# A change to a kernel

A Trainium2 kernel in raw Bass. Each change is traced through the code before it is run; then its result is given, and at the end why.

## The inputs

From the reference program:

~~~python
D_MODEL = 1024
BATCH = 1
SEQ = 1024
DEPTH = 1
CHUNK = 64
N_MEM = 256
EPS = 1e-6
GLA_HEADS = 4
GLA_DK = 64
GLA_DV = 128
GLA_WIDTH = GLA_HEADS * GLA_DV
GLA_KW = GLA_HEADS * GLA_DK
GATE_RANK = 16
GATE_TAU = 16.0
SG_WIDTH = D_MODEL - GLA_WIDTH
SG_GROUPS = 4
SG_GROUP_CH = SG_WIDTH // SG_GROUPS
SG_BLOCK = 128
X_HEADS = 4
X_HEAD_DIM = D_MODEL // X_HEADS
D_FF = -(-8 * D_MODEL // (3 * 256)) * 256
OFF_Q = 0
OFF_K = OFF_Q + GLA_KW
OFF_V = OFF_K + GLA_KW
OFF_G = OFF_V + GLA_WIDTH
OFF_A = OFF_G + GLA_WIDTH
OFF_U = OFF_A + GATE_RANK
OFF_SV = OFF_U + SG_WIDTH
D_IN = OFF_SV + SG_WIDTH
kernel_name = "hybrid_gla_gmlp_memxattn_sandwich"
_drawn_inputs = setup_inputs
def setup_inputs(seed: int = 0) -> dict:
    key = jax.random.key(seed)
    ks = jax.random.split(key, 24)
    L = DEPTH
    def w(k, shape, fan_in):
        return jax.random.normal(k, shape, jnp.float32) * (fan_in ** -0.5)
    def gain(k, shape):
        return 1.0 + 0.02 * jax.random.normal(k, shape, jnp.float32)
    def small(k, shape):
        return 0.02 * jax.random.normal(k, shape, jnp.float32)
    return {
        "x": jax.random.normal(ks[0], (BATCH, SEQ, D_MODEL), jnp.float32),
        "mem": jax.random.normal(ks[1], (BATCH, N_MEM, D_MODEL), jnp.float32),
        "norm_mix_pre": gain(ks[2], (L, D_MODEL)),
        "w_in": w(ks[3], (L, D_MODEL, D_IN), D_MODEL),
        "w_gate_up": w(ks[4], (L, GATE_RANK, GLA_KW), GATE_RANK),
        "b_gate": 0.5 + 0.1 * jax.random.normal(ks[5], (L, GLA_KW), jnp.float32),
        "gla_onorm": gain(ks[6], (L, GLA_WIDTH)),
        "sg_ln_g": gain(ks[7], (L, SG_WIDTH)),
        "sg_ln_b": small(ks[8], (L, SG_WIDTH)),
        "w_spatial": 0.5 * w(ks[9], (L, SG_GROUPS, SG_BLOCK, SG_BLOCK), SG_BLOCK),
        "b_spatial": gain(ks[10], (L, SG_GROUPS, SG_BLOCK)),
        "w_out": w(ks[11], (L, GLA_WIDTH + SG_WIDTH, D_MODEL), GLA_WIDTH + SG_WIDTH),
        "norm_mix_post": gain(ks[12], (L, D_MODEL)),
        "norm_x_pre": gain(ks[13], (L, D_MODEL)),
        "norm_mem": gain(ks[14], (L, D_MODEL)),
        "w_xq": w(ks[15], (L, D_MODEL, D_MODEL), D_MODEL),
        "w_xkv": w(ks[16], (L, D_MODEL, 2 * D_MODEL), D_MODEL),
        "w_xo": w(ks[17], (L, D_MODEL, D_MODEL), D_MODEL),
        "norm_x_post": gain(ks[18], (L, D_MODEL)),
        "norm_ffn_pre": gain(ks[19], (L, D_MODEL)),
        "w_ffn_gu": w(ks[20], (L, D_MODEL, 2 * D_FF), D_MODEL),
        "w_ffn_down": w(ks[21], (L, D_FF, D_MODEL), D_FF),
        "norm_ffn_post": gain(ks[22], (L, D_MODEL)),
    }
def setup_inputs(seed=0):
    import zlib
    import numpy as np
    out = dict(_drawn_inputs(seed))
    spreads = {}
    factors = {'gla_onorm': 5.458,
     'sg_ln_g': 8.0,
     'sg_ln_b': 8.0,
     'b_spatial': 5.197,
     'norm_mix_post': 3.613,
     'norm_x_pre': 4.205,
     'norm_mem': 2.992,
     'norm_x_post': 13.821,
     'norm_ffn_pre': 11.247,
     'norm_ffn_post': 22.961}
    for name, (base, spread) in spreads.items():
        noise = np.random.default_rng([zlib.crc32(name.encode()), seed]).standard_normal(out[name].shape)
        drawn = base * np.exp(spread * noise) if base else spread * noise
        out[name] = __import__('jax').numpy.asarray(drawn.astype(out[name].dtype))
    for name, factor in factors.items():
        out[name] = (out[name] * factor).astype(out[name].dtype)
    return out
~~~

## The kernel

This version passes the check below. Parts that the changes do not touch are left out, as marked.

~~~python
from contextlib import ExitStack
import concourse.bass as bass
from concourse import mybir
F32 = mybir.dt.float32
F32R = mybir.dt.float32r
ACT = mybir.ActivationFunctionType
ALU = mybir.AluOpType
AX = mybir.AxisListType
P = 128
EPS = 1e-6
CHUNK = 64
HEADS = 4
# ... lines 13 to 18 left out
def build(nc, x, x_t, mem, mem_t, w_in, w_a, w_gate_up, b_gate, sg_ln_g, sg_ln_b,
# ... lines 20 to 23 left out
    KT, TT, MT = D // P, T // P, NM // P
    CW = 512
# ... lines 26 to 147 left out
    with ctx:
# ... lines 149 to 179 left out
        resid = place("resid", [P, TT, D], F32, at["resid"])
# ... lines 181 to 230 left out
        sums34_hi = place("sums34_hi", [P, KT, CW], F32R, at["w_hi"])
        sums34_lo = place("sums34_lo", [P, KT, CW], F32R, at["w_lo"])
# ... lines 233 to 259 left out
        def a_of(kind, k):
# ... lines 261 to 272 left out
            return sums34_hi[:, o + k, :], sums34_lo[:, o + k, :]
# ... lines 274 to 284 left out
        Z, TR, U, O = 3, 4, 6, 7
        SUF = TR
        def kv_psum(rows, c, pr):
            return ps[rows, (U, TR + 1)[c], pr * P:(pr + 1) * P]
        def o_psum(rows, h):
            return ps[rows, (O, TR)[h % 2], (h // 2) * DV:(h // 2 + 1) * DV]
        def a_psum(t):
            return ps[:, (TR + 1, U)[t % 2], 0:P]
        def z_psum(t):
            return ps[:, (Z, O)[t % 2], 0:KW]
        def sg_psum(t, h):
            return ps[:, (U, O)[t % 2], h * P:(h + 1) * P]
        def x_bank(i):
            return i % 2
        def z_bank(i):
            return 2 + i % 2
        def y_bank(i):
            return 6 + i % 2
        XX, YY = (4, 5, 2, 3), (0, 1, 6, 7)
        def sem(name):
            return ctx.enter_context(nc.semaphore(name))
        raw_landed = [sem(f"raw_landed{i}") for i in range(NRAW_DEEP)]
        gu_landed = [[sem(f"gu_landed{i}{h}") for h in range(2)] for i in range(3)]
        small_landed, part_landed = sem("small_landed"), sem("part_landed")
        gains_landed = sem("gains_landed")
        tok_landed = [sem(f"tok_landed{i}") for i in range(2)]
        x_back = [sem(f"x_back{i}") for i in range(TT)]
        stored, out_stored = [sem(f"stored{i}") for i in range(9)], sem("out_stored")
        consts = sem("consts")
        mem_landed = [sem(f"mem_landed{i}") for i in range(2)]
        mem_hi, mem_hi_dve, mem_lo = sem("mem_hi"), sem("mem_hi_dve"), sem("mem_lo")
        mem_cols_ready, mem_rows_turned, mem_rows_ready = (sem("mem_cols_ready"), sem("mem_rows_turned"),
                                                           sem("mem_rows_ready"))
        xt_landed, xt_hi, xt_lo = [sem(f"xt_landed{k}") for k in range(KT)], sem("xt_hi"), sem("xt_lo")
        ws_landed, ws_ready = sem("ws_landed"), sem("ws_ready")
        hi_split, lo_split = sem("hi_split"), sem("lo_split")
        squared, rstd_ready, xh_ready = sem("squared"), sem("rstd_ready"), sem("xh_ready")
        tr_done, tr_hi, tr_lo, tr_lower = sem("tr_done"), sem("tr_hi"), sem("tr_lo"), sem("tr_lower")
        xh_lower = sem("xh_lower")
        mm_done, free_act, free_dve = sem("mm_done"), sem("free_act"), sem("free_dve")
        kv_hi_done, wa_ready = sem("kv_hi_done"), sem("wa_ready")
        a_read, a_turned, a_ready = sem("a_read"), sem("a_turned"), sem("a_ready")
        z_done, z_read, gate_e, gate_l, loga_ready = (sem("z_done"), sem("z_read"), sem("gate_e"),
                                                      sem("gate_l"), sem("loga_ready"))
        suf_done, suf_read, kdec_ready = sem("suf_done"), sem("suf_read"), sem("kdec_ready")
        u_done, state_ready, o_done, gla_ready = (sem("u_done"), sem("state_ready"), sem("o_done"),
                                                  sem("gla_ready"))
        bn_ready, ln_ready, sg_done, mix_ready = sem("bn_ready"), sem("ln_ready"), sem("sg_done"), sem("mix_ready")
        y_squared, resid_ready = sem("y_squared"), sem("resid_ready")
        top_ready, exp_ready, probs_ready = sem("top_ready"), sem("exp_ready"), sem("probs_ready")
        pre_landed, post_landed = sem("pre_landed"), sem("post_landed")
        x_raw = sem("x_raw")
        s1_sum, s2_sum, s4_sum = sem("s1_sum"), sem("s2_sum"), sem("s4_sum")
        s1_hi, s2_hi, s34_hi = sem("s1_hi"), sem("s2_hi"), sem("s34_hi")
        s1_ready, s2_ready, s34_ready = sem("s1_ready"), sem("s2_ready"), sem("s34_ready")
        ring_hi, ring_lo, prod = sem("ring_hi"), sem("ring_lo"), sem("prod")
        t_done, p1_done, p5_done, u2_done = [sem(f"t_done{i}") for i in range(2)], sem("p1_done"), sem("p5_done"), sem("u2_done")
        g0_done, silu0_done, silu1_done = sem("g0_done"), sem("silu0_done"), sem("silu1_done")
        up0_done, up1_done, h0_done, h1_done = sem("up0_done"), sem("up1_done"), sem("h0_done"), sem("h1_done")
        u2_stored, p5_stored = [sem(f"u2_stored{i}") for i in range(2)], [sem(f"p5_stored{i}") for i in range(3)]
        r_landed, r_stored, s_stored, pool_sums = sem("r_landed"), sem("r_stored"), sem("s_stored"), sem("pool_sums")
        wd_landed, wd_summed, wd_stored = sem("wd_landed"), sem("wd_summed"), sem("wd_stored")
        pair_landed = [sem(f"pair_landed{i}") for i in range(4)]
        c_part, c21_done = {c: sem("part_" + c) for c in ("p1", "p2", "p6", "p5", "p7", "p3")}, sem("c21_done")
        c22_squared = sem("c22_squared")
        scaled_done, final_ready = sem("scaled_done"), sem("final_ready")
        act_own, dve_own, pool_own = sem("act_own"), sem("dve_own"), sem("pool_own")
        def y_first(kind, t):
            return t + 1 + (TT if kind == "o" else 0)
        def wait_mem_hi(eng, k):
            if k in (2, 3):
                eng.wait_ge(mem_hi_dve, k - 1)
            else:
                eng.wait_ge(mem_hi, k + 1 if k < 2 else k - 1)
        def wait_free(eng, n):
            if n >= MM_BANKS:
                who = freed_by(STEPS[n - MM_BANKS])
                eng.wait_ge(free_act if who == "act" else free_dve, free_count(n - MM_BANKS, who))
        def stage_of(m):
            no = stage_no(m)
            if no < 3:
                return stage[:, no, :]
            return stage_a[no - 3][:, :] if no < 6 else stage_b[:, no - 6, :]
        def bank(n, w=CW):
            return ps[:, n % MM_BANKS, 0:w]
        def tr_source(g):
            kind, i = g
            if kind == "mix":
                v = resid[:, i, :]
            elif kind == "probs":
                return [half[:, i, h * P:(h + 1) * P] for h in range(4)] + \
                       [tok[:, i % 2, h * P:(h + 1) * P] for h in range(4)]
            else:
                v = tok[:, i % 2, :]
            return [v[:, k * P:(k + 1) * P] for k in range(KT)]
        def tr_target(g, b, hi):
            kind, i = g
            w = act_hi if hi else act_lo
            o = i * P + b * CHUNK
            return w[:, :, o:o + CHUNK]
        def tr_bank(g, b):
            return ps[:, TR + 2 * TR_PAIR[TRNO[g]] + b, :].rearrange("p (a n) -> p a n", a=KT)
        def piece_gain(p):
            name, _ = CHUNKS[p // 4]
            if name == "wo":
                return pre["gla"] if p % 4 < 2 else None
            return pre["x"] if name == "s" else None
        def split_parts(p):
            g = piece_gain(p)
            c, j = divmod(p, 4)
# ... lines 395 to 409 left out
        def splits_lo(eng, parts):
            for g, r, dst in parts:
                h = dst(w_hi).bitcast(F32)
                if g is None:
                    last = nc.vector.tensor_tensor(dst(w_lo), r, h, ALU.subtract)
                else:
                    last = nc.vector.scalar_tensor_tensor(out=dst(w_lo), in0=r, scalar=g, in1=h,
                                                          op0=ALU.mult, op1=ALU.subtract)
# ... lines 418 to 425 left out
        def _(sp):
# ... lines 427 to 441 left out
                sp.dma_start(raw_buf(p), w[first + 4 * b + j].rearrange(
                    "p (k n) -> p k n", k=2)).then_inc(raw_landed[raw_no(p)], 16)
            def xt_in(k):
                sp.dma_start(xT_raw[:, k, :], x_t[k]).then_inc(xt_landed[k], 16)
            for h in range(2):
                if h == 0:
                    sp.dma_start(mem_first[:, :], mem_t[:, 0:NVEC + 4 * NM]).then_inc(mem_landed[0], 16)
                else:
                    sp.dma_start(memT_raw[:, 4:8, :], mem_t[:, NVEC + 4 * NM:].rearrange(
                        "p (k n) -> p k n", k=4)).then_inc(mem_landed[1], 16)
                piece(h)
            for p in range(2, NPIECE):
                if p in XT_BEFORE:
                    xt_in(XT_BEFORE[p])
                piece(p)
                if p == 32:
                    sp.wait_ge(mm_done, SNO["xv", 1, 3] + 1)
                    sp.dma_start(raw_a[:, :, :], w_a.rearrange("p (k n) -> p k n", k=KT)).then_inc(part_landed, 16)
                    sp.wait_ge(free_dve, free_count(SNO["xq", 1, 7], "dve"))
                    sp.dma_start(wsT[:, :, :], w_spatial).then_inc(ws_landed, 16)
                if p == 4 * CNO[("g", 0)] + 3:
                    for no in range(9):
                        sp.wait_ge(stored[no], 16 * stage_uses(no, 32))
                    sp.dma_start(gain[:, 0:GW], sg_ln_g[0:1, :].broadcast_to([P, GW])).then_inc(gains_landed, 16)
                    sp.dma_start(gain[:, GW:D], sg_ln_b[0:1, :].broadcast_to([P, GW])).then_inc(gains_landed, 16)
                if p == 4 * CNO[("wo", 0)] + 3:
                    sp.wait_ge(ln_ready, TT)
                    sp.dma_start(gain[:, :], norm_mix_post[0:1, :].broadcast_to([P, D])).then_inc(gains_landed, 16)
                c, j = divmod(p, 4)
                if c in (CNO[("wo", 1)], CNO[("s", 0)]):
                    for t in ((2 * j - 2, 2 * j - 1) if c == CNO[("wo", 1)] else (2 * j + 6, 2 * j + 7)):
                        if 0 <= t < TT:
                            sp.wait_ge(tr_done, TRNO["mix", t] + 1)
                            sp.dma_start(resid[:, t, :], xd[t]).then_inc(x_back[t], 16)
                if p == 4 * CNO[("o", 0)] + 3:
                    sp.wait_ge(resid_ready, TT)
                    sp.dma_start(gain[:, :], norm_x_post[0:1, :].broadcast_to([P, D])).then_inc(gains_landed, 16)
            def gu_load(i, half):
                sp.dma_start(wraw[gu_set(i)][half][:, :, :],
                             w_gu[i, half].rearrange("p (a n) -> p a n", a=2)).then_inc(gu_landed[gu_set(i)][half], 16)
            sp.wait_ge(lo_split, splits(NPIECE - 2))
            sp.dma_start(gain_pre[:, :], norm_ffn_pre[0:1, :].broadcast_to([P, D])).then_inc(pre_landed, 16)
            sp.wait_ge(lo_split, splits(NPIECE - 1))
            gu_load(0, 1)
            gu_load(0, 0)
            for t in range(TT):
                if t == TT - 1:
                    sp.wait_ge(s2_ready, 1)
                    gu_load(1, 0)
                    sp.wait_ge(tr_done, TRNO["xn3", TT - 2] + 1)
                    gu_load(1, 1)
                sp.wait_ge(resid_ready, TT + t + 1)
                sp.dma_start(x_dram[t], resid[:, t, :]).then_inc(x_back[t], 16)
            sp.wait_ge(tr_done, TRNO["xn3", TT - 1] + 1)
            gu_load(2, 1)
            sp.wait_ge(s34_ready, 3)
            gu_load(2, 0)
            sp.dma_start(gain_post[:, :], norm_ffn_post[0:1, :].broadcast_to([P, D])).then_inc(post_landed, 16)
            wdk = w_down.rearrange("(h k p) (g n) -> h k p g n", h=2, p=P, g=2)
            for i in range(1, FT):
                sp.wait_ge(ring_lo, PNO["p4", i] + 1)
                for j in (3, 4) if i == 1 else (i + 2,) if 2 < i < FT - 2 else ():
                    gu_load(j, 1)
                    gu_load(j, 0)
                k = i - WD_LAG
                if 0 < k <= FP:
                    sp.wait_ge(wd_summed, 4 * k)
                    for h in range(2):
                        sp.dma_start(wd_dram[k - 1][:, 2 * h:2 * h + 2, :], wdh[h][:, :, :]).then_inc(wd_stored, 16)
                    sp.wait_ge(wd_stored, 32 * k)
                if 0 <= k < FP:
                    for h in range(2):
                        sp.dma_start(wdh[h][:, :, :], wdk[h, k]).then_inc(wd_landed, 16)
            def pair_load(n):
                m = ORDER[n]
                kind, k = DOWN[m // FP], m % FP
                if n < 2:
                    sp.wait_ge(ring_lo, PNO["p4", FT - 2] + 1)
                elif n < 4:
                    sp.wait_ge(ring_lo, PNO["p4", FT - 1] + 1)
                else:
                    sp.wait_ge(ring_lo, NPROD + 2 * (n - 4) + 2)
                a = A_OF[kind]
                if a == "a11":
                    sp.wait_ge(u2_stored[k % 2], 16 * (k // 2 + 1))
                elif a == "a12":
                    sp.wait_ge(u2_stored[(k + FP) % 2], 16 * ((k + FP) // 2 + 1))
                elif a == "a22":
                    sp.wait_ge(p5_stored[(k + FP) % 3], 16 * ((k + FP) // 3 + 1))
                elif a in ("s1", "s3"):
                    sp.wait_ge(r_stored, 32 * (k + 1))
                else:
                    sp.wait_ge(s_stored, 32 * (k + 1))
                sp.dma_start(pairs[n % 4][:, 0, :], h_dram[a][k]).then_inc(pair_landed[n % 4], 16)
                if kind in B_OF:
                    sp.wait_ge(wd_stored, 32 * (k + 1))
                    b = wd_dram[k][:, B_OF[kind], :]
                else:
                    b = wdk[int(kind == "p2" or kind == "p3"), k][:, int(kind == "p3"), :]
                sp.dma_start(pairs[n % 4][:, 1, :], b).then_inc(pair_landed[n % 4], 16)
            for n, m in enumerate(ORDER):
                pair_load(n)
                if m >= PAIRS - FP:
                    continue
                if m == 2 * FP:
                    sp.wait_ge(prod, NPROD + FP)
                    sp.wait_ge(h1_done, FT)
                    sp.wait_ge(pool_sums, 3 * FP)
                    for s, n in ((u2_stored[0], FP), (u2_stored[1], FP), (p5_stored[0], 8), (p5_stored[1], 7),
                                 (p5_stored[2], 7), (r_stored, 2 * FP), (s_stored, 2 * FP), (wd_stored, 2 * FP)):
                        sp.wait_ge(s, 16 * n)
# ... lines 553 to 563 left out
        def _(pool):
# ... lines 565 to 592 left out
                    s = squares(job) - 1
                    if kind == "gla":
                        n = 4
                        link(pool.tensor_scalar(var[:, 0:4], ss[:, s % 2, 0:4], x_eps[:, t:t + 1], None, ALU.add))
                    else:
                        n = 1
                        halves = kind in ("wo_y", "o_y") or kind == "ffn_y" and t >= 4
                        if kind == "ffn_y" and t >= 4:
                            pool.wait_ge(c22_squared, t - 3)
                        other = ssh[:, t:t + 1] if halves else ss[:, s % 2, 1:2]
                        if kind == "o_x" and t in WHOLE:
                            link(pool.tensor_scalar(var[:, 0:1], ss[:, s % 2, 0:1], EPS, None, ALU.add))
                        else:
                            link(pool.tensor_scalar(var[:, 0:1], ss[:, s % 2, 0:1], other, EPS,
                                                    ALU.add, ALU.add))
                j = JNO[job]
                dst = rstd[:, j % 4, 0:n]
                if kind == "mem":
                    dst = mem_rstd[:, t:t + 1]
                elif kind == "x":
                    dst = x_rstd[:, t:t + 1]
                    link(pool.tensor_scalar(x_eps[:, t:t + 1], var[:, 0:1], EPS, None, ALU.mult))
                ins = pool.tensor_tensor(out=dst, in0=var[:, 0:n], in1=mhalf[:, 0:n], op=ALU.pow)
                ins.then_inc(rstd_ready, 1)
                pool.wait_ge(rstd_ready, j + 1)
            def store(n):
                o, r = divmod(n, 16)
                b, r = divmod(r, 8)
                if o:
                    pool.wait_ge(free_act, free_count(SNO["xo", b, r], "act"))
                else:
                    pool.wait_ge(free_dve, free_count(SNO["xq", b, r], "dve"))
                pool.dma_start((o_dram if o else s_dram)[4 * b + r // 2][:, r % 2 * CW:(r % 2 + 1) * CW],
                               stage_of(n)).then_inc(stored[stage_no(n)], 16)
            rstd_of(("mem", 0))
            rstd_of(("mem", 1))
            for r, src in ((0, w_gate_up[0]), (CHUNK, b_gate[0:1, :])):
                pool.dma_start(wg[r:r + src.shape[0], :], src).then_inc(small_landed, 16)
            at_step = {SNO["xo" if n >= 16 else "xq", n % 16 // 8, n % 8]: n for n in range(32)}
            for n in range(len(STEPS)):
                for t in X_SQUARE.get(n, ()):
                    rstd_of(("x", t))
                if n in at_step:
                    store(at_step[n])
            for no in range(9):
                pool.wait_ge(stored[no], 16 * stage_uses(no, 32))
            pool.memset(a_rows[:, :, :], 0.0).then_inc(consts, 1)
            pool.wait_ge(consts, 5)
            pool.memset(a_rows[:, :, CHUNK:CHUNK + 1], 1.0).then_inc(consts, 1)
            pool.wait_ge(consts, 6)
            pool.wait_ge(squared, squares(("x", 7)))
            pool.memset(state[:, 1, 1, :, :], 0.0).then_inc(consts, 1)
# ... lines 645 to 650 stand in the diff
                    pool.wait_ge(h0_done, i + 1)
                    pool.dma_start(h_dram["a11"][i], u2).then_inc(u2_stored[i % 2], 16)
                    pool.wait_ge(h1_done, i + 1)
                    pool.dma_start(h_dram["a21"][i], p5).then_inc(p5_stored[i % 3], 16)
                    continue
                k = i - FP
                pool.wait_ge(u2_stored[k % 2], 16 * (k // 2 + 1))
                pool.wait_ge(p5_stored[k % 3], 16 * (k // 3 + 1))
                if k:
                    pool.wait_ge(r_stored, 32 * k)
                    pool.wait_ge(s_stored, 32 * k)
                pool.dma_start(r11, h_dram["a11"][k]).then_inc(r_landed, 16)
                pool.dma_start(r21, h_dram["a21"][k]).then_inc(r_landed, 16)
                pool.wait_ge(r_landed, 32 * (k + 1))
                link(pool.tensor_tensor(out=r11, in0=r11, in1=r21, op=ALU.subtract))
                pool.dma_start(h_dram["s3"][k], r11).then_inc(r_stored, 16)
                pool.wait_ge(h0_done, i + 1)
                pool.dma_start(h_dram["a12"][k], u2).then_inc(u2_stored[i % 2], 16)
                pool.wait_ge(h1_done, i + 1)
                pool.dma_start(h_dram["a22"][k], p5).then_inc(p5_stored[i % 3], 16)
                pool.tensor_tensor(out=r21, in0=r21, in1=p5, op=ALU.add).then_inc(pool_sums, 1)
                pool.tensor_tensor(out=s2b, in0=p5, in1=r11, op=ALU.subtract).then_inc(pool_sums, 1)
                pool.wait_ge(pool_sums, 3 * k + 2)
                pool.dma_start(h_dram["s1"][k], r21).then_inc(r_stored, 16)
                pool.dma_start(h_dram["s2"][k], s2b).then_inc(s_stored, 16)
                pool.tensor_tensor(out=s4b, in0=u2, in1=s2b, op=ALU.subtract).then_inc(pool_sums, 1)
                pool.wait_ge(pool_sums, 3 * k + 3)
                pool.dma_start(h_dram["s4"][k], s4b).then_inc(s_stored, 16)
            pool.wait_ge(s_stored, 32 * FP)
            pool.wait_ge(r_stored, 32 * FP)
            pool.drain()
            for t in range(TT):
                if t >= 4:
                    pool.wait_ge(final_ready, 2 * (t - 3))
                rstd_of(("ffn_y", t))
        @block.scalar
        def _(act):
            own = [0]
            def link(ins):
                own[0] += 1
                ins.then_inc(act_own, 1)
                act.wait_ge(act_own, own[0])
            memd = mem[0].rearrange("(t p) d -> t p d", p=P)
            xd = x[0].rearrange("(t p) d -> t p d", p=P)
            JUNK = ps[:, Z, :]
            def square(job, parts, junk=JUNK):
                s = squares(job) - 1
                if s >= 2:
                    prev = [j for j in JOBS if j[0] != "ln"][s - 2]
                    act.wait_ge(rstd_ready, JNO[prev] + 1)
                sc = DV ** -0.5 if len(parts) == 4 else D ** -0.5
                for i, p_ in enumerate(parts):
# ... lines 703 to 874 left out
            def sum34_in(t):
# ... lines 876 to 878 left out
                nc.scalar.activation(sums34_hi[:, :, cols], resid[:, t - 4, :].rearrange("p (a n) -> p a n", a=8),
                                     ACT.Copy).then_inc(s34_hi, 1)
# ... lines 881 to 1019 left out
        def _(dve):
# ... lines 1021 to 1048 left out
            def tr_evac(g):
                n = TRNO[g]
                if g[0] == "xn3":
# ... lines 1052 to 1055 left out
                    if t < 4:
                        dve.wait_ge(tr_hi, 2 * n + 2)
                        hi, lo = (w[:, :, cols].rearrange("p k (b n) -> p k b n", b=2) for w in (act_hi, act_lo))
                        nc.vector.tensor_tensor(lo, ps[:, b0:b0 + 2, :].rearrange("p b (k n) -> p k b n", k=KT),
                                                hi.bitcast(F32), ALU.subtract).then_inc(tr_lo, 2)
# ... lines 1061 to 1068 left out
                    nc.vector.tensor_tensor(a[:, 0:4, :], a[:, 0:4, :], both[:, 0:4, :],
                                            ALU.subtract).then_inc(dve_own, 1)
# ... lines 1071 to 1076 left out
                    nc.vector.tensor_tensor(b[:, 4:8, :], both[:, 4:8, :], a[:, 0:4, :],
                                            ALU.subtract).then_inc(s2_sum, 1)
# ... lines 1079 to 1082 left out
                    nc.vector.tensor_tensor(act_lo[:, 4:8, cols], both[:, 4:8, :],
                                            act_hi[:, 4:8, cols].bitcast(F32), ALU.subtract).then_inc(tr_lo, 2)
                    dve.wait_ge(s2_sum, t - 3)
                    nc.vector.tensor_tensor(a[:, 4:8, :], a[:, 4:8, :], b[:, 4:8, :],
                                            ALU.subtract).then_inc(s4_sum, 1)
                    return
                for b in range(2):
                    dve.wait_ge(tr_hi, 2 * n + b + 1)
                    nc.vector.tensor_tensor(tr_target(g, b, False), tr_bank(g, b),
                                            tr_target(g, b, True).bitcast(F32), ALU.subtract).then_inc(tr_lo, 1)
# ... lines 1093 to 1115 left out
            def gate(t):
# ... lines 1117 to 1119 left out
                nc.vector.scalar_tensor_tensor(out=za, in0=zm, scalar=2.0, in1=z_psum(t),
                                               op0=ALU.mult, op1=ALU.subtract).then_inc(z_read, 1)
                dve.wait_ge(gate_l, t + 1)
                nc.vector.tensor_tensor(za, zm, za, ALU.subtract).then_inc(loga_ready, 1)
            def evac(n):
                kind, b, t = STEPS[n]
                if kind in ("xk", "xv"):
                    f = 4 * b + t + (KT if kind == "xv" else 0)
                    dve.wait_ge(kv_hi_done, f + 1)
                    nc.vector.tensor_tensor(kv_lo[:, f, :], bank(n, NM), kv_hi[:, f, :].bitcast(F32),
                                            ALU.subtract).then_inc(free_dve, 1)
# ... lines 1131 to 1170 left out
                elif kind == "sv":
# ... lines 1172 to 1177 left out
                    link(nc.vector.tensor_scalar(hv, hv, mv[:, t % 2, 0:1], rstd[:, JNO["ln", t] % 4, 0:1],
                                                 ALU.subtract, ALU.mult))
# ... lines 1180 to 1251 left out
            def ring_out(n):
                kind, i = SEQ[n]
                dve.wait_ge(ring_hi, n + 1)
                nc.vector.tensor_tensor(w_lo[:, 1, n % RING, :], b_of(kind, i),
                                        w_hi[:, 1, n % RING, :].bitcast(F32), ALU.subtract).then_inc(ring_lo, 1)
            def pair_out(n):
                m = ORDER[n]
                dve.wait_ge(ring_hi, NPROD + 2 * n + 2)
                nc.vector.tensor_tensor(pair_at(m, False), pairs[n % 4], pair_at(m, True).bitcast(F32),
                                        ALU.subtract).then_inc(ring_lo, 2)
            def sum1_out(t):
                up = slice(t * P, (t + 1) * P)
                dve.wait_ge(s1_hi, t - 3)
                nc.vector.tensor_tensor(act_hi[:, 0:4, up], resid[:, t, 0:CW].rearrange("p (a n) -> p a n", a=4),
                                        sums12_hi[:, t - 4, 0:4, :].bitcast(F32), ALU.subtract).then_inc(s1_ready, 1)
            def sum2_out(t):
                up = slice(t * P, (t + 1) * P)
                dve.wait_ge(s2_hi, t - 3)
                nc.vector.tensor_tensor(act_lo[:, 0:4, up], resid[:, t, CW:D].rearrange("p (a n) -> p a n", a=4),
                                        sums12_hi[:, t - 4, 4:8, :].bitcast(F32), ALU.subtract).then_inc(s2_ready, 1)
            def sum34_out(t):
                j = t - 4
                cols = slice(j * P, (j + 1) * P)
                dve.wait_ge(s34_hi, j + 1)
                nc.vector.tensor_tensor(sums34_lo[:, :, cols], resid[:, j, :].rearrange("p (a n) -> p a n", a=8),
                                        sums34_hi[:, :, cols].bitcast(F32), ALU.subtract).then_inc(s34_ready, 1)
            def gu_sum1(i):
                for h in range(2):
                    dve.wait_ge(gu_landed[gu_set(i)][h], 16 * gu_uses(i))
                nc.vector.tensor_tensor(gate_up(i, 2), gate_up(i, 0), gate_up(i, 2),
                                        ALU.subtract).then_inc(t_done[i % 2], 1)
            def gu_sum3(i):
                nc.vector.tensor_tensor(gate_up(i, 0), gate_up(i, 1), gate_up(i, 0),
                                        ALU.subtract).then_inc(t_done[i % 2], 1)
            def gu_sum2(i):
                dve.wait_ge(t_done[i % 2], 4 * (i // 2) + 1)
                nc.vector.tensor_tensor(t2[i % 2][:, :], gate_up(i, 1), gate_up(i, 2), ALU.subtract).then_inc(t_done[i % 2], 1)
            def gu_sum4(i):
                dve.wait_ge(t_done[i % 2], 4 * (i // 2) + 3)
                nc.vector.tensor_tensor(gate_up(i, 3), gate_up(i, 3), t2[i % 2][:, :], ALU.subtract).then_inc(t_done[i % 2], 1)
# ... lines 1292 to 1313 left out
            def wd_sum(k, s):
                if s == 0:
                    dve.wait_ge(wd_landed, 32 * (k + 1))
                    nc.vector.tensor_tensor(wd[0], wd[1], wd[0], ALU.subtract).then_inc(wd_summed, 1)
                    nc.vector.tensor_tensor(wd[1], wd[3], wd[1], ALU.subtract).then_inc(wd_summed, 1)
                    return
                dve.wait_ge(wd_summed, 4 * k + 2)
                nc.vector.tensor_tensor(wd[3], wd[3], wd[0], ALU.subtract).then_inc(wd_summed, 1)
                dve.wait_ge(wd_summed, 4 * k + 3)
                nc.vector.tensor_tensor(wd[2], wd[2], wd[3], ALU.subtract).then_inc(wd_summed, 1)
# ... lines 1324 to 1330 left out
            def xt_split(k):
                dve.wait_ge(xt_hi, XT_NO[k] + 1)
                nc.vector.scalar_tensor_tensor(out=act_lo[:, k, :], in0=xT_raw[:, k, :],
                                               scalar=pre["mix"][:, k:k + 1], in1=act_hi[:, k, :].bitcast(F32),
                                               op0=ALU.mult, op1=ALU.subtract).then_inc(xt_lo, 1)
# ... lines 1336 to 1339 left out
            for h in range(2):
                dve.wait_ge(mem_landed[h], 16)
                for k in range(4 * h, 4 * h + 4):
                    wait_mem_hi(dve, k)
                    nc.vector.scalar_tensor_tensor(out=memT_lo[:, k, :], in0=mem_raw(k),
                                                   scalar=pre["mem"][:, k:k + 1], in1=memT_hi[:, k, :].bitcast(F32),
                                                   op0=ALU.mult, op1=ALU.subtract).then_inc(mem_lo, 1)
# ... lines 1347 to 1349 left out
            for n in range(len(STEPS)):
# ... lines 1351 to 1353 left out
                    xh(("xn2" if STEPS[n - 2][0] == "wo" else "xn3", STEPS[n - 2][2]))
                kv = n > 0 and STEPS[n - 1][0] in ("xk", "xv")
                new = n > 0 and STEPS[n - 1][:2] in (("wo", 1), ("o", 1))
                then = evac(n - 1) if kv or new else None
                if new:
                    then()
                    then = None
                for g in TR_AT[n]:
                    tr_evac(g)
                if n > 0 and not kv and not new:
                    then = evac(n - 1)
                for p in SPLIT_AT[n]:
                    split(p)
                if n == len(STEPS) - 1:
                    ring_out(0)
                    ring_out(1)
                    gu_sum1(0)
                    gu_sum3(0)
                if n in XT_AT:
                    xt_split(XT_AT[n])
                if n == 5:
                    dve.wait_ge(consts, 1)
                    dve.wait_ge(rstd_ready, JNO["mem", 1] + 1)
                    for t in range(MT):
                        nc.vector.tensor_scalar(mem_cols[:, t, :], ident[:, :], 0.0, mem_rstd[:, t:t + 1],
                                                ALU.mult, ALU.add).then_inc(mem_cols_ready, 1)
                if n == 8:
                    dve.wait_ge(mem_rows_turned, 1)
                    for h in range(2):
                        nc.vector.tensor_copy(mem_rows[:, h * NM:(h + 1) * NM],
                                              ps[:, TR, 0:NM]).then_inc(mem_rows_ready, 1)
                if STEPS[n] == ("xo", 1, 7):
                    dve.wait_ge(ws_landed, 16)
                    nc.vector.memset(wsT[CHUNK:P, :, 0:CHUNK], 0.0).then_inc(ws_ready, 1)
                if STEPS[n] == ("q", 0, 2):
                    dve.wait_ge(part_landed, 16)
                    dve.wait_ge(mm_done, SNO["q", 0, 1] + 1)
                    link(nc.vector.tensor_copy(wa_hi, raw_a[:, :, :]))
                    nc.vector.tensor_tensor(wa_lo, raw_a[:, :, :], wa_hi.bitcast(F32),
                                            ALU.subtract).then_inc(wa_ready, 1)
                if then:
                    then()
                for kind, t in TR_AT[n]:
                    if kind == "xn3" and t >= 4:
                        sum1_out(t)
                        sum2_out(t)
            tr_evac(("xn3", 6))
            ring_out(2)
            ring_out(3)
            sum1_out(6)
            sum2_out(6)
# ... lines 1405 to 1411 stand in the diff
            gu_sum3(1)
            gu_sum2(1)
            ring_out(7)
            for t in (5, 6, 7):
                sum34_out(t)
            ring_out(8)
            gu_sum4(0)
            gu_sum4(1)
            for n in range(NPROD):
                if n != PNO["p7", 0]:
                    gu_add(n)
                k = SEQ[n][1] - int(SEQ[n][0] == "p7") - WD_LAG
                if SEQ[n][0] in ("p4", "p7") and k in range(FP):
                    wd_sum(k, int(SEQ[n][0] == "p7"))
                e = n + RING
                if e < NPROD:
                    if e > 8:
                        ring_out(e)
                    if SEQ[e] == ("p1", 2):
                        gu_add(PNO["p7", 0])
                    if SEQ[e][0] == "p1":
                        gu_sum1(SEQ[e][1])
                        gu_sum3(SEQ[e][1])
                        gu_sum2(SEQ[e][1])
                    elif SEQ[e][0] == "p2":
                        gu_sum4(SEQ[e][1])
                elif (e - NPROD) % 2:
                    pair_out((e - NPROD) // 2)
            def final(t):
                h, j = divmod(t, 4)
                one = ps[:, XX[j], :] if h else c11[j // 2][:, j % 2, :]
                two = (c22 if h else c12)[j // 2][:, j % 2, :]
                dst = c11[j // 2][:, j % 2, :]
                if h == 1:
                    dve.wait_ge(c21_done, j + 1)
                dve.wait_ge(squared, squares(("ffn_y", t)))
                if h == 0:
                    nc.vector.tensor_tensor(two, two, gain_post[:, CW:D], ALU.mult).then_inc(scaled_done, 1)
                nc.vector.tensor_tensor(dst, one, gain_post[:, 0:CW], ALU.mult).then_inc(scaled_done, 1)
                dve.wait_ge(x_back[t], 48)
                dve.wait_ge(rstd_ready, JNO["ffn_y", t] + 1)
                r = rstd[:, JNO["ffn_y", t] % 4, 0:1]
                for part, src in ((1, two), (0, dst)) if h else ((0, dst), (1, two)):
                    dve.wait_ge(scaled_done, 2 * t + 2 if h == 0 else t + 9 - part)
                    cs = slice(part * CW, (part + 1) * CW)
                    nc.vector.scalar_tensor_tensor(out=resid[:, t, cs], in0=src, scalar=r, in1=resid[:, t, cs],
                                                   op0=ALU.mult, op1=ALU.add).then_inc(final_ready, 1)
            for m in range(PAIRS):
                kind = DOWN[m // FP]
                if m % FP == FP - 1 and kind in ("p2", "p7", "p3"):
                    dn_add(kind)
                if m + 4 in POS and pair_in_ring(m + 4):
# ... lines 1464 to 1476 left out
        def _(pe):
# ... lines 1478 to 1670 left out
                            pe.wait_ge(lo_split, splits(4 * c + k // 2))
                        qs, ts = slice(pair * P, (pair + 1) * P), slice(hf * CW, (hf + 1) * CW)
                        ins = three(bank(n), (w_hi[:, s, k, qs], w_lo[:, s, k, qs]),
                                    (act_hi[:, k, ts], act_lo[:, k, ts]), k == 0, k == KT - 1)
                    ins.then_inc(mm_done, 1)
                elif kind == "k":
                    if t == 0:
                        pe.wait_ge(wa_ready, 1)
                    linear(n, t, RANK + KW, KW - RANK)
                    if t:
                        turn_gate(t - 1)
                    if t >= 2:
                        gate(t - 2)
                else:
                    first = {"wo": "mix", "s": "xn2", "o": "probs"}.get(kind)
                    if first and b == 0:
                        pe.wait_ge(tr_lo, 2 * (TRNO[first, t] + 1))
                    linear(n, t)
                    if kind == "v" and t == 0:
                        turn_gate(TT - 1)
                    if kind == "v" and t < 2:
                        gate(TT - 2 + t)
            def product(n):
                kind, i = SEQ[n]
                pe.wait_ge(ring_lo, n + 1)
                x, y, z = x_bank(i), y_bank(i), z_bank(i)
                if kind == "p1":
                    if i == 0:
                        pe.wait_ge(tr_lo, 2 * (TRNO["xn3", 3] + 1))
                    if i < 2:
                        last = max(m for m in range(len(STEPS)) if m % MM_BANKS == x)
                        pe.wait_ge(free_dve, free_count(last, "dve"))
                    else:
                        pe.wait_ge(silu1_done, i - 1)
                elif kind == "p5":
                    if i == 0:
                        pe.wait_ge(s1_ready, 4)
                        pe.wait_ge(tr_lo, 2 * (TRNO["xn3", 6] + 1))
                    if i >= 2:
                        pe.wait_ge(up0_done, i - 1)
                elif kind == "p2":
                    if i == 0:
                        last = max(m for m in range(len(STEPS)) if m % MM_BANKS == z)
                        pe.wait_ge(free_dve, free_count(last, "dve"))
                    elif i == 1:
                        pe.wait_ge(squared, squares(("o_x", TT - 1)))
                    else:
                        pe.wait_ge(g0_done, i - 1)
                elif kind == "p6":
                    if i == 0:
                        pe.wait_ge(s2_ready, 4)
                    pe.wait_ge(p1_done, i + 1)
                elif kind == "p3":
                    if i == 0:
                        pe.wait_ge(s34_ready, 4)
                    pe.wait_ge(p5_done, i + 1)
                elif kind == "p7":
                    pe.wait_ge(u2_done, i + 1)
                else:
                    pe.wait_ge(up1_done, i + 1)
                b = {"p2": z, "p5": y, "p3": y}.get(kind, x)
                s = n % RING
                dst = ps[:, b, :]
                if kind in ("p5", "p6"):
                    dst = dst.rearrange("p (a n) -> p a n", a=4)
                for k in range(4):
                    fs = slice(k * P, (k + 1) * P)
                    ins = three(dst, (w_hi[:, 1, s, fs], w_lo[:, 1, s, fs]), a_of(kind, k),
                                k == 0 and kind in ("p1", "p2", "p5"), k == 3,
                                kind in ("p6", "p7", "p4", "p3"))
                    if n == 2 and k == 3:
                        transposes(("xn3", 7), range(0, 4))
                    elif n == 3 and k == 0:
                        transposes(("xn3", 7), range(4, KT))
                ins.then_inc(prod, 1)
            for n in range(NPROD):
                product(n)
            def down(m, j, last):
                q, k = divmod(m, FP)
                kind = DOWN[q]
                hi, lo = pair_at(m, True), pair_at(m, False)
                ts = slice(j * P, (j + 1) * P)
                return three(ps[:, (XX, YY)[q % 2][j], :], (hi[:, 0, ts], lo[:, 0, ts]), (hi[:, 1, :], lo[:, 1, :]),
                             k == 0 and kind in ("p1", "p2", "p5"), last, kind in ("p6", "p7", "p4", "p3"))
            for m in range(PAIRS - FP):
                q, k = divmod(m, FP)
                kind = DOWN[q]
                pe.wait_ge(ring_lo, NPROD + 2 * POS[m] + 2)
                if k == 0:
                    if kind == "p1":
                        pe.wait_ge(g0_done, FT)
                    elif kind == "p2":
                        pe.wait_ge(silu1_done, FT)
                        pe.wait_ge(up0_done, FT)
                    else:
                        pe.wait_ge(c_part[{"p6": "p1", "p5": "p2", "p7": "p6", "p3": "p5"}[kind]], 2)
                for j in range(4):
                    ins = down(m, j, k == FP - 1)
                ins.then_inc(prod, 1)
            pe.wait_ge(c_part["p7"], 2)
            for js in ((0, 1), (2,), (3,)):
                for m in range(PAIRS - FP, PAIRS):
                    pe.wait_ge(ring_lo, NPROD + 2 * POS[m] + 2)
                    for j in js:
                        ins = down(m, j, m == PAIRS - 1)
                        if m == PAIRS - 1:
                            ins.then_inc(c21_done, 1)
_INS = ["x", "x_t", "mem", "mem_t", "w_in", "w_a", "w_gate_up", "b_gate", "sg_ln_g", "sg_ln_b",
        "w_spatial", "w_out", "norm_mix_post", "w_xq", "w_xkv",
        "w_xo", "norm_x_post", "norm_ffn_pre", "w_ffn_gu", "w_ffn_down", "norm_ffn_post"]
# ... lines 1781 to 1816 left out
~~~

## The check

Each version is built for the chip and then run in the instruction-level simulator with its race detector on. The run must end, and the outputs must be finite and agree with the reference within bounds. A version can fail by a data race, a semaphore race, a deadlock, NaN or inf, wrong values, a read of memory that it has not written, or a refusal by the build. The simulator fills memory that was never written with NaN and refuses most reads of bytes that still belong to an earlier tile.

## Change 1, to the kernel above

~~~diff
--- before.py
+++ after.py
@@ -645,6 +645,9 @@
             pool.wait_ge(consts, 7)
             for job in JOBS[10:JNO["ffn_y", 0]]:
                 rstd_of(job)
+            pool.wait_ge(s34_hi, 1)
+            pool.tensor_tensor(out=sums34_lo[:, :, 0:P], in0=resid[:, 0, :].rearrange("p (a n) -> p a n", a=8),
+                               in1=sums34_hi[:, :, 0:P].bitcast(F32), op=ALU.subtract).then_inc(s34_ready, 1)
             for i in range(FT):
                 u2, p5 = u2b[i % 2], p5b[i % 3]
                 if i < FP:
@@ -1405,7 +1408,6 @@
             xh(("xn3", 7))
             gu_sum2(0)
             ring_out(4)
-            sum34_out(4)
             tr_evac(("xn3", 7))
             sum2_out(7)
             ring_out(6)
~~~

### Trace

1. The hunks, in order.
- Hunk 1 (Pool): after `rstd_of(job)` for `JOBS[10:JNO["ffn_y", 0]]`, it adds `pool.wait_ge(s34_hi, 1)` and a subtract from `resid[:, 0, :]` and `sums34_hi[:, :, 0:P]` into `sums34_lo[:, :, 0:P]`, with `then_inc(s34_ready, 1)`.
- Hunk 2 (DVE): it removes `sum34_out(4)` between `ring_out(4)` and `tr_evac(("xn3", 7))`.

2. Are the operands the same work? In the removed call t = 4, so j = 0, `cols` is 0:128, and it waits on `s34_hi` for 1. The source is `resid[:, 0, :]`, 1024 elements seen as [128, 8, 128]. The new call has the same source, slices, dtypes and operation. No element goes missing or is computed twice, so the values are unchanged if ordered.

3. Is the instruction legal on Pool? All three operands are SBUF tensors: `resid` and `sums34_lo` are placed by `place`, and `sums34_hi` sits at `at["w_hi"]`. None is PSUM, which the Trainium skill's PSUM page denies to GpSimd. The new output is F32R through a 2-input subtract, the form the DVE used. Nothing printed refuses it.

4. Are the bytes read written first? `sum34_in(t)` on ACT reads `resid[:, t - 4, :]` and writes `sums34_hi[:, :, cols]` with `.then_inc(s34_hi, 1)`. The first increment belongs to t = 4 if ACT calls it in order; those call sites are left out, but the removed code leaned on the same count of 1. The DVE write behind `resid[:, 0, :]` is signalled by `s4_sum`. ACT's wait for that is in left-out lines, yet ACT read the same bytes before signalling, so Pool's read inherits that order.

5. Does the Pool write to `sums34_lo` disturb old readers of `w_lo`? Columns 0:128 of every k sit at `at["w_lo"]`. The same PE matmuls read w_hi and w_lo together in `three`, and ACT has to be clear of them to overwrite w_hi. The precise wait is in lines left out, so no hazard can be shown here.

6. Can it deadlock? Pool reaches the new wait after the last pre-FFN rstd and then waits for ACT's first sum34 split. That split depends on DVE's `s4_sum` for xn3 tile 4, earlier in DVE's program than the removed call. Pool's following work, `h0_done` and `h1_done`, comes out of products that need PE's `pe.wait_ge(s34_ready, 4)` only at p3. No printed edge runs back from there to `s34_hi`. No cycle appears.

7. Who meets the waits on `s34_ready`? Before: four increments, all from DVE, in the order t = 4, 5, 6, 7. After: one from Pool (t = 4) and three from DVE (t = 5, 6, 7), since `for t in (5, 6, 7): sum34_out(t)` remains. The total is still 4, so `pe.wait_ge(s34_ready, 4)` in p3 is met only when all have come.

8. The other waiter is SP: `sp.wait_ge(s34_ready, 3)` ahead of `gu_load(2, 0)`. Before, value 3 meant exactly t = 4, 5, 6. Now it can be DVE's 5, 6, 7 with Pool's absent, or Pool's plus DVE's 5 and 6. Is there an order that removes this? Pool waits for `s34_hi` at 1; DVE's `sum34_out(5)` waits for `s34_hi` at 2. Both are released by ACT, and neither waits for the other. The three `sum34_out` calls have no wait on Pool's increment; between the old place and them stand `gu_sum3(1)`, `gu_sum2(1)` and `ring_out(7)`, none of which prints a wait on Pool's sum. Pool's `rstd_of` work precedes its own increment but does not bind that increment to DVE's later ones.

9. What follows from the ambiguity? With Pool late, SP passes at 3 from DVE alone and loads `wraw[gu_set(2)][0]` while Pool may still read `resid[:, 0, :]`. Whether the two share bytes depends on placement lines left out, so a data race is possible but unproved. The ambiguous wait itself is visible on every schedule: different increments can satisfy 3.

10. Do Pool's neighbours matter? The next Pool instruction is the wait on `h0_done` and a DMA from `u2`, which touches none of the new output. DVE's following `tr_evac(("xn3", 7))` has its own `s4_sum` and `tr_hi` waits, so losing `sum34_out(4)` takes away only `s34_hi` 1, superseded by count 2 at t = 5.

11. Weighing: arithmetic, legality and liveness hold. The fault is that `s34_ready` now has two unordered producers and a partial threshold of 3. That is structural, ahead of any possible overwrite through `gu_load(2, 0)`. The forecast is that the race detector reports a semaphore race on `s34_ready`.

Verdict before the run: it fails with a semaphore race (chance of passing: 6 in 100).

### Result

The version failed with a semaphore race.

~~~text
SemaphoreRace: SP (I-351) waits for semaphore $207 s34_ready >= 3, which can be met by Pool (I-1288) (incremented it to 1), DVE (I-5085) (incremented it to 2), DVE (I-5087) (incremented it to 3) and also by DVE (I-5085) (incremented it to 2), DVE (I-5087) (incremented it to 3), DVE (I-5089) (incremented it to 4): on hardware the wait may pass after either.
~~~

## Trying a fix

Step 8 found it: SP (I-351) wants 3 on `s34_ready`; Pool (I-1288) with DVE (I-5085, I-5087) gives it, and so do I-5085, I-5087 and I-5089 alone. A repair must put Pool's increment first; a DVE wait where `sum34_out(4)` stood also orders the later DVE work.

~~~diff
--- before.py
+++ after.py
@@ -1409,4 +1409,5 @@
             gu_sum2(0)
             ring_out(4)
+            dve.wait_ge(s34_ready, 1)
             tr_evac(("xn3", 7))
             sum2_out(7)
~~~

Only Pool can bring `s34_ready` to 1 before DVE's three increments, so 3 again means t = 4, 5, 6 and PE's 4 stays complete. The risk is a cycle: Pool needs its rstd jobs and `s34_hi` at 1. The first are likely finished before `xh(("xn3", 7))`, and the removed call waited for the second at this very place. A data race behind unprinted placements remains possible, but the wait restores the old order for later DVE writes. Chance of passing: 88 in 100.

The patched version passed the check.

The run confirms that the order holds in the simulator; the patched version was not run on a chip. The patch cures the ambiguous wait but adds more order than needed: all DVE work after the wait, from `tr_evac(("xn3", 7))` on, is held behind Pool's subtract, giving up that overlap. A wait just before `for t in (5, 6, 7):` would also fix the count, untested. The sentence above that a repair must put Pool's increment first is too strict: it is enough that DVE's increment for t = 7 comes after Pool's, since the count of 3 then still needs Pool's with t = 5 and 6, or that Pool's increment gets its own semaphore on which SP and PE also wait. The first was not run. That the rstd jobs finish earlier was a guess at left-out lines.

## Why change 1 failed

The message shows a wait that two sets of increments can meet. The rule behind it: an increment that a wait for at least a count did not count is safe when it is ordered after the wait, or after the increments that the wait counted, and races when it is ordered after neither and a set with it in place of a counted one can also meet the wait. If the wait counts Pool's increment with DVE's for t = 5 and 6, DVE's for t = 7 is ordered neither after SP's wait nor after Pool's increment. Before the change one engine's program order supplied all four increments, so the partial count named fixed tiles.

A chip can meet this ambiguity too: as the message says, SP's wait may pass there without Pool's increment. What stays ordered is less than before. The Trainium skill says VectorE is strict FIFO, so every set of three includes t = 5 and 6, and PE still waited for all four. Whether SP's load needs Pool's sum rests on buffer placement, which is not printed, and no chip run was made.

The trace in hindsight. The forecast was right; steps 7 and 8 decided it. Step 10 is not supported by the printed lines where it says "has its own `s4_sum` and `tr_hi` waits". In the printed t >= 4 path, `tr_evac` increments `s4_sum` and waits for `s2_sum`; the printed `tr_hi` wait there is under `if t < 4`, and other waits may stand in the lines left out. Step 8's list between the old place and the remaining sums omits `tr_evac(("xn3", 7))`, `sum2_out(7)` and `ring_out(6)`. Steps 4, 5, 6 and 9 lean on left-out lines. The passing run bears out step 6 for the patched version, which finished without a deadlock. It does not settle step 9's possible data race, since there SP's wait does include Pool's increment. In the failing run Pool's increment came first; no run with Pool last is shown.

To carry over. When one of several increments of a semaphore moves to another engine, check every wait below the total: if the producers are unordered, a partial threshold can be met by different sets, so order each increment that the wait must not count after the wait or after all those that it must count, or give the moved increment its own semaphore and recount each wait.
